# A change to a kernel

A Trainium2 kernel in Tile. Each change is traced through the code before it is run; then its result is given, and at the end why.

## The inputs

From the reference program:

~~~python
D_MODEL = 1024
BATCH = 1
SEQ = 256
DEPTH = 2
DEC_BATCH = 8
DEC_SEQ = 1
PAST_LEN = 2048
PAGE_SIZE = 128
N_EVEN = (DEPTH + 1) // 2
N_ODD = DEPTH // 2
D_FF = 2816
NORM_EPS = 1e-6
Q_BLOCK = 128
NEG_INF = -1e30
GDN_HEADS = 4
GDN_DK = 128
GDN_DV = 128
GDN_QK = GDN_HEADS * GDN_DK
GDN_VW = GDN_HEADS * GDN_DV
GDN_CONV_DIM = 2 * GDN_QK + GDN_VW
CONV_W = 4
GDN_CHUNK = 64
DIFF_HEADS = 4
DIFF_DQK = 64
DIFF_DV = 2 * DIFF_DQK
DIFF_QK = DIFF_HEADS * 2 * DIFF_DQK
DIFF_VW = DIFF_HEADS * DIFF_DV
DIFF_EPS = 1e-5
EVEN_IN = GDN_CONV_DIM + GDN_VW + 2 * GDN_HEADS + 2 * DIFF_QK + DIFF_VW
EVEN_OUT = GDN_VW + DIFF_VW
MLA_HEADS = 8
MLA_NOPE = 128
MLA_ROPE = 64
MLA_V = 128
Q_LORA = 384
KV_LORA = 256
ROPE_THETA = 10000.0
MLA_IN = Q_LORA + KV_LORA + MLA_ROPE
MLA_OUT = MLA_HEADS * MLA_V
MLA_SCALE = (MLA_NOPE + MLA_ROPE) ** -0.5
kernel_name = 'hybrid_gdn_diff_mla_macaron_step'
~~~

The reference program's inputs, by name, type and shape:

~~~text
x_prompt: float32 [1, 256, 1024]
x_sample: float32 [8, 1, 1024]
state_gdn_conv: float32 [1, 8, 3, 1536]
state_gdn_rec: float32 [1, 8, 4, 128, 128]
cache_diff_k: float32 [1, 160, 128, 8, 64]
cache_diff_v: float32 [1, 160, 128, 4, 128]
cache_mla_ckv: float32 [1, 160, 128, 256]
cache_mla_kpe: float32 [1, 160, 128, 64]
page_table: int32 [8, 16]
ffn_norm: float32 [2, 2, 1024]
mix_norm: float32 [2, 1024]
ffn_w_gate: float32 [2, 2, 1024, 2816]
ffn_w_up: float32 [2, 2, 1024, 2816]
ffn_w_down: float32 [2, 2, 2816, 1024]
even_w_in: float32 [1, 1024, 3592]
gdn_conv_w: float32 [1, 4, 1536]
gdn_a_log: float32 [1, 4]
gdn_dt_bias: float32 [1, 4]
gdn_norm: float32 [1, 128]
diff_lambda: float32 [1, 4, 64]
diff_subln: float32 [1, 128]
even_w_out: float32 [1, 1024, 1024]
mla_w_in: float32 [1, 1024, 704]
mla_q_norm: float32 [1, 384]
mla_w_uq: float32 [1, 384, 1536]
mla_kv_norm: float32 [1, 256]
mla_w_ukv: float32 [1, 256, 2048]
mla_w_out: float32 [1, 1024, 1024]
final_norm: float32 [1024]
~~~

## The kernel

This version passes the check below. Parts that the changes do not touch are left out, as marked.

~~~python
import math
from contextlib import ExitStack
import numpy as np
import concourse.bass as bass
import concourse.tile as tile
from concourse import mybir
from concourse._compat import with_exitstack
F32 = mybir.dt.float32
F32R = mybir.dt.float32r
I32 = mybir.dt.int32
AF = mybir.ActivationFunctionType
OP = mybir.AluOpType
AX = mybir.AxisListType
D = 1024
KD = 8
NP = 256
NS = 8
NT = NP + NS
# ... lines 19 to 21 left out
EPS = 1e-6
# ... lines 23 to 32 left out
def _consts0():
# ... lines 34 to 36 left out
    def add(name, a):
        a = np.asarray(a, np.float32).reshape(128, -1)
        off[name] = (sum(c.shape[1] for c in cols), a.shape[1])
        cols.append(a)
# ... lines 41 to 53 left out
    add("mapsel", np.stack([(np.arange(8)[None, :] == 2 * h + (p[:, None] >= 64)) for h in range(4)], 1))
    add("maskH", np.where(p[None, :] % 8 == p[:, None] % 8, 0.0, NEG))
# ... lines 56 to 61 stand in the diff
    add("hmk", np.broadcast_to(shm % 8 == 2 * (shm // 8 % 4) + shm // 64, (128, 128)))
    add("ohb", p[:, None] == r32[None, :] % 8)
# ... lines 64 to 67 left out
    def add(name, a):
        a = np.asarray(a, np.float32).reshape(128, -1)
        off[name] = (sum(c.shape[1] for c in cols), a.shape[1])
        cols.append(a)
# ... lines 72 to 89 left out
for _name, _w in (("ffn", 32), ("mix", 16), ("fin", 8), ("cw", 48), ("dtb", 4), ("alog", 4), ("gn", 1),
                  ("sub", 1), ("qn", 3), ("kvn", 2), ("lam", 256), ("pi", 1)):
# ... lines 92 to 99 stand in the diff
class Clock:
    SEM = 100.0
    def __init__(self):
        self.free = {}
# ... lines 104 to 107 left out
        self.pipe = 0.0
        self.hw = 0.0
        self.last = {}
    def pool(self, pool, bufs):
        clk = self
        class Pool:
            def tile(self, shape, dt, tag="", name="", bufs=bufs):
                t = pool.tile(shape, dt, tag=tag or name, name=name or tag, bufs=bufs)
                ring = clk.rings.setdefault((id(pool), tag or name), [])
                clk.base[t.tensor.name] = max([0.0] + [max(x[4], x[5]) for x in clk.reg.get(ring[-bufs], [])]) if len(ring) >= bufs else 0.0
                ring.append(t.tensor.name)
                clk.nn = getattr(clk, "nn", 0) + 1
                clk.al = getattr(clk, "al", {})
                clk.al.setdefault((id(pool), tag or name), []).append([t.tensor.name, clk.nn, clk.nn, bufs])
                clk.byname = getattr(clk, "byname", {})
                clk.byname[t.tensor.name] = clk.al[(id(pool), tag or name)][-1]
                return t
# ... lines 125 to 134 left out
    def when(self, ap, write):
        n, p0, p1, lo, hi = self.region(ap)
        t = self.base.get(n, 0.0)
        for a in self.reg.get(n, ()):
            if a[0] < p1 and p0 < a[1] and a[2] < hi and lo < a[3]:
                t = max(t, a[4], a[5] if write else 0.0)
        return t
# ... lines 142 to 176 left out
            if "tile_position" in k:
# ... lines 178 to 193 left out
    def note(self, eng, name, a, k):
        out = k["out"] if "out" in k else a[0]
        rest = a if "out" in k else a[1:]
# ... lines 197 to 210 stand in the diff
            if eng != "POOL":
                t = self.hw = max(t, self.hw) + 450.0
            b = 4.0 * self.size(out) * out.shape[0]
            self.pipe = max(self.pipe, t + 700.0) + b / 350.0
# ... lines 215 to 225 left out
    def wrap(self, engine, eng):
        clk = self
# ... lines 228 to 236 left out
    def run(self, threads, done):
        ts = [{"p": i, "g": g, "t": 0.0, "w": None} for i, g in enumerate(threads)]
        while ts:
# ... lines 240 to 243 left out
            now = self.free.get("PE", 0.0)
            can = [t for t in ts if not t["w"]]
            assert can, [t["w"] for t in ts]
# ... lines 247 to 259 stand in the diff
                t["w"] = y
            else:
                t["t"] = y
class Done(dict):
    def __init__(self, clk):
        self.clk = clk
    def add(self, name):
        self[name] = self.clk.seg
@with_exitstack
def hybrid_trunk_kernel(ctx: ExitStack, tc: tile.TileContext, wall, xT, wba, vecs, cst0, cst1, ident_d, convst,
# ... lines 270 to 272 left out
    clk = Clock()
    T, V, S, G, Q = (clk.wrap(e, n) for e, n in ((nc.tensor, "PE"), (nc.vector, "DVE"), (nc.scalar, "ACT"),
                                                 (nc.gpsimd, "POOL"), (nc.sync, "SP")))
    done = Done(clk)
    sb = clk.pool(ctx.enter_context(tc.tile_pool(name="sb", bufs=1)), 1)
# ... lines 278 to 288 stand in the diff
    class Stream:
        def __init__(self):
# ... lines 291 to 330 left out
    def hilo(h, l, src, w=None):
        if w is None:
            S.activation(h, src, AF.Copy)
            V.tensor_tensor(l, src, h.bitcast(F32), OP.subtract)
# ... lines 335 to 351 stand in the diff
    for _ in range(N_RAW):
        W.dma()
    x = sb.tile([128, KD, NT], F32, name="x")
# ... lines 355 to 357 left out
    ident = sb.tile([128, 128], F32, name="ident")
# ... lines 359 to 362 left out
    ones = sb.tile([128, 128], F32, name="ones")
# ... lines 364 to 372 left out
    def new_xw(tags=("xh", "xl"), dt=F32R):
        return tuple(sb.tile([128, KD, NT], dt, tag=t, name="w" + t) for t in tags)
    def sumsq_k(acc, k):
        if k == 0:
            G.tensor_tensor(acc, x[:, 0, :], x[:, 0, :], OP.mult)
        else:
# ... lines 379 to 421 stand in the diff
    state = {}
    def x_update(m, p, scale, xw, wname, woff, acc):
        V.scalar_tensor_tensor(x[:, m, :], p, scale, x[:, m, :], op0=OP.mult, op1=OP.add)
        if xw is not None:
            hilo(xw[0][:, m, :], xw[1][:, m, :], x[:, m, :], vc(wname, woff + m))
        sumsq_k(acc, m)
    def ffn(f, wname, woff, use_next=True):
        xh, xl = state["xw"]
        with tc.tile_pool(name=f"ffn{f}", bufs=1) as ap_:
# ... lines 431 to 434 left out
            rt = rstd_thread(state["acc"], 1.0 / D, EPS, box, "r")
# ... lines 436 to 464 left out
            acc = sb.tile([128, NT], F32, tag="acc", name="acc", bufs=2)
# ... lines 466 to 474 left out
        G.indirect_dma_start(out=out, out_offset=None, in_=src, in_offset=bass.IndirectOffsetOnAxis(ap=ix, axis=0))
# ... lines 476 to 479 left out
    class Loader:
# ... lines 481 to 484 left out
        def add(self, slots):
            self.free += slots
            while self.free and len(self.tiles) < len(self.index):
                slot = self.free.pop(0)
                pool, tag, shape = slot
                t = pool.tile(shape, F32, tag=tag, name=self.name, bufs=1)
                if len(shape) > 2:
                    t = t.rearrange("p a b -> p (a b)")
                t = t[:, 0:self.width]
                src, ix = self.index[len(self.tiles)]
                G.indirect_dma_start(out=t, out_offset=None, in_=src, in_offset=bass.IndirectOffsetOnAxis(ap=ix, axis=0))
                self.tiles.append(t)
                self.slot.append(slot)
                done.add((self.name, len(self.tiles) - 1))
        def release(self, *ns):
            self.add([self.slot[n] for n in ns])
# ... lines 501 to 507 stand in the diff
            yield from load.wait(*part)
            for s in range(n):
                for g in range(4):
# ... lines 511 to 516 stand in the diff
        yield
        t = ps(tag)
        T.transpose(t[:, 0:128], m.to_broadcast([128, 128]), ident)
        mk = small("mk", 128, 1)
        V.tensor_tensor(mk, t[:, 0:128], cc("maskH"), OP.add)
        M = small("tM", 1)
        V.tensor_reduce(M, mk, axis=AX.X, op=OP.max, negate=True)
        sm = small("tsm", 1)
# ... lines 525 to 533 left out
    def weigh(o, pT, load, strips, vs, dv):
        w = dv // 4
        for v, n in enumerate(strips):
            yield from load.wait(n)
            if v == 3:
                for j in range(4):
                    mm(o[32 * j:32 * j + 8, w * j:w * j + w], pT[0:8, 128:136], vs[0:8, w * j:w * j + w], start=False, stop=False,
                       tile_position=(0, 32 * j))
# ... lines 542 to 546 left out
    state["acc"] = sb.tile([128, NT], F32, tag="acc", name="acc", bufs=2)
# ... lines 548 to 568 left out
        V.tensor_reduce(s, t, axis=AX.X, op=OP.add)
# ... lines 570 to 576 left out
    LK = Loader("dk", 1024, [(kpool, ptk[:, i, 4 * b + g:4 * b + g + 1]) for b in range(NS) for i in range(2) for g in range(4)],
# ... lines 578 to 581 left out
    def mixer0():
        with tc.tile_pool(name="m0", bufs=1) as mp_:
            mp = clk.pool(mp_, 1)
            xh, xl = state["xw"]
            box = {}
            rt = rstd_thread(state["acc"], 1.0 / D, EPS, box, "r")
            def c0(name, i=0, n=None):
                o, w = OFF0[name]
                return cst[:, o + i:o + (i + n if n else w)]
            ya, yb = new_xw(("ya", "yb"), F32)
            DQ, DK, DV = ya[:, 0:4, :], ya[:, 4:8, :], yb[:, 0:4, :]
            VT = yb.rearrange("p a b -> p (a b)")[:, 4 * NT:4 * NT + 1024].rearrange("p (b c) -> p b c", b=2)
            S2 = mp.tile([128, 12, NT], F32, name="S2")
            CP = mp.tile([128, 12, 11], F32, name="CP")
            Q0, K0, V0 = S2[:, 0:4, :], S2[:, 4:8, :], S2[:, 8:12, :]
# ... lines 597 to 603 stand in the diff
                    next(rt, None)
                    block(p[:, :NT], xh, xl, range(4, 8), False, True)
                    finish(rt)
# ... lines 607 to 612 left out
                    elif g == "dv":
                        V.tensor_tensor(DV[:, h, :], p[:, :NT], rb, OP.mult)
                    elif g == "z":
# ... lines 616 to 622 stand in the diff
                        r = t1("xr", NT + 3)
                        G.memset(r[:, 0:3], 0.0)
                        V.tensor_tensor(r[:, 3:NT + 3], p[:, :NT], rb, OP.mult)
                        y, t = t1("cv"), t1("ct")
# ... lines 627 to 638 left out
                    if name == "gk3":
# ... lines 640 to 650 left out
                        done.add("ba")
                        yield
                    if name == "gv3":
                        Q.dma_start(o_conv, CP)
# ... lines 655 to 675 stand in the diff
            def g2k(name):
                return mp.tile([128, 512], F32, tag="g2k", name=name, bufs=8)
            def mixed():
                return [[mp.tile([128, 2, NT], F32R, tag="g2k", name="mix", bufs=8) for _ in range(2)] for _ in range(2)]
# ... lines 680 to 684 left out
            def v3(t, a=8):
                return t.rearrange("p (a b) -> p a b", a=a)
            egl = mp.tile([128, 2, 8], F32, name="egl")
            SS = mp.tile([128, 4, 128], F32, name="SS")
            def gdn():
                yield from wait("gk3")
                for base, n0 in ((4, "gk"), (0, "gq")):
                    yield from wait(n0 + "3")
# ... lines 693 to 696 left out
                yield from wait("ba")
                ba = state["ba"]
                bp = ps("pd")
# ... lines 700 to 723 left out
                cp = ps("pd")
# ... lines 725 to 741 left out
                bet8 = beta.rearrange("p t h -> p (t h)")[:, 0:8]
# ... lines 743 to 747 left out
                V.tensor_tensor(v3(dg), c0("E")[:, None, :].to_broadcast([128, 8, 64]),
                                gc[:, :, None].to_broadcast([128, 8, 64]), OP.mult)
                yield
                gr = ps("pd")
                mm(gr, c0("bones"), dg, start=True, stop=True)
                dec = g2k("dec")
                V.tensor_tensor(v3(dec), v3(gr), gc[:, :, None].to_broadcast([128, 8, 64]), OP.subtract)
                V.tensor_scalar(dec, dec, 0.0, None, op0=OP.min)
# ... lines 756 to 781 stand in the diff
                    vp = ps("pd")
                    for h in range(4):
                        T.transpose(vp[:, h * 128:h * 128 + 128], V0[:, h, b * 128:b * 128 + 128], ident)
                    vb = g2k("VB")
                    V.tensor_tensor(v3(vb, 4), v3(vp, 4), vbc[:, 4 * b:4 * b + 4, None].to_broadcast([128, 4, 128]), OP.mult)
                    VB.append(vb)
                done.add("gvp")
                yield
                U, TT, Y = g2k("U"), g2k("TT"), g2k("Y")
                E3 = c0("E")[:, None, :].to_broadcast([128, 8, 64])
# ... lines 792 to 805 stand in the diff
                    V.tensor_tensor(v3(Y), v3(yp), c0(f"M{s}")[:, None, :].to_broadcast([128, 8, 64]), OP.mult)
# ... lines 807 to 817 stand in the diff
                    kp = ps("pd")
                    for h in range(4):
                        T.transpose(kp[:, h * 128:h * 128 + 128], K0[:, h, b * 128:b * 128 + 128], ident)
                    kb, ke = g2k("KB"), g2k("KE")
# ... lines 822 to 825 left out
                for b in range(2):
                    up, wpp = ps("pb"), (ps("pd"), ps("pd"))
# ... lines 828 to 844 left out
                    vp = ps("pb")
# ... lines 846 to 850 left out
                    op_, sp = ps("pd"), ps("pb")
# ... lines 852 to 866 left out
            def gdn_s():
                yield from wait("gb", "gv3")
                KQ = mp.tile([128, 4, 8, 2], F32, name="KQ")
# ... lines 870 to 876 left out
                p = ps("pd")
                mm(p[:, 0:64], ones[0:8, :], gb[0:8, :], start=True, stop=True)
                egs = small("egs", 32, 1)
                S.activation(egs, p[:, 0:32], AF.Exp)
                bes = small("bes", 32, 1)
# ... lines 882 to 887 stand in the diff
                p = ps("pd")
                mm(p[:, 0:32], ones, kq, start=True, stop=True)
                qk = small("qks", 32, 1)
# ... lines 891 to 897 left out
                for b in range(NS):
                    r = rt_[b]
                    p = ps("pd")
# ... lines 901 to 907 left out
                    d = small("gsd", 4)
                    V.tensor_tensor(d, h8(vsv)[:, :, b], av[:, :, 0], OP.subtract)
                    V.tensor_tensor(d, d, h8(bes)[:, :, b], OP.mult)
                    V.tensor_tensor(o, d, h8(qk)[:, :, b], OP.mult)
# ... lines 912 to 927 stand in the diff
                    if b + 1 < NS:
                        rt_[b + 1] = mp.tile([128, 4, 128], F32, tag="rec", name="rec", bufs=1)
                        Q.dma_start(rt_[b + 1], rec[b + 1])
                    yield
                done.add("gdns")
            vsv = small("vsv", 32, 1)
# ... lines 934 to 948 stand in the diff
                    q = QR[gr].rearrange("p s (h b) -> p s h b", h=4)[:, :, :, b:b + 1].to_broadcast([32, 4, 4, 8])
                    V.tensor_tensor(QW[b % 2][gr, :, :, g, :], q, c0("hmk")[gr].rearrange("p (s h m) -> p s h m", s=4, h=4), OP.mult)
            def dpv():
                yield from wait("dq3")
# ... lines 953 to 959 left out
                yield from wait("dk3")
# ... lines 961 to 964 left out
                p = ps("pd")
# ... lines 966 to 970 left out
                yield from wait("dv3")
                Q.dma_start(o_v, DV)
                for b in range(2):
                    p = ps("pd")
# ... lines 975 to 978 left out
                p = ps("pd")
# ... lines 980 to 984 left out
            def diff_p():
                yield from wait("vtok")
                for h in range(4):
                    at = {}
                    for qb in range(2):
                        nk = 128 * (qb + 1)
                        pm = ps("pd"), ps("pd")
# ... lines 992 to 998 stand in the diff
                        mx = small("dmx", 2)
                        V.tensor_reduce(mx, s3, axis=AX.X, op=OP.max, negate=True)
                        sm = small("dsm", 2)
# ... lines 1002 to 1009 left out
                        p = ps("pd")
# ... lines 1011 to 1016 left out
                    p = ps("pd")
                    for qb in range(2):
                        for kb in range(qb + 1):
                            mm(p[:, qb * 128:qb * 128 + 128], VT[:, kb, h * 128:h * 128 + 128], at[qb][:, kb * 128:kb * 128 + 128],
                               start=kb == 0, stop=kb == qb)
                    S.activation(DQ[:, h, 0:NP], p[:, 0:NP], AF.Copy)
# ... lines 1023 to 1043 stand in the diff
                    done.add(("dsc", b))
                    yield
            def diff_v():
                for b in range(NS):
                    yield from wait(("dsc", b), "vtok")
                    r_ = inverse(state["sm", b], c0, "pd")
                    yield from weigh(po, PE_[b % 2][1], LV, range(4 * b, 4 * b + 4), VS, 512)
                    V.tensor_tensor(r_, r_, state["coef"], OP.mult)
# ... lines 1052 to 1066 stand in the diff
                    o = ps("pa")
                    block(o[:, :NT], mh, ml, range(4), True, True)
# ... lines 1069 to 1073 left out
            def post_g():
                yield from wait("gdnp", "gdns", "proj")
                mh, ml = (Halves(t) for t in mixed())
# ... lines 1077 to 1083 stand in the diff
                done.add("outg")
            def post_d():
                yield from wait("diffp", "diffs", "outg")
                mh, ml = (Halves(t) for t in mixed())
                state["mix"] = mh, ml
                def app(i, r):
                    V.scalar_tensor_tensor(DQ[:, i, :], DQ[:, i, :], vc("sub"), r[:, :NT], op0=OP.mult, op1=OP.mult)
                    V.tensor_scalar(DQ[:, i, :], DQ[:, i, :], 1.0 - LAM_INIT, None, op0=OP.mult)
                    hilo(mh[:, i, :], ml[:, i, :], DQ[:, i, :])
                yield from head_norm([DQ[:, i, :] for i in range(4)], 1.0, 1.0 / 128, 1e-5, app)
                h2, l2 = new_xw()
# ... lines 1095 to 1101 stand in the diff
    LK = Loader("mk", 1280, [(kpepool, pt[:, 4 * b + g:4 * b + g + 1]) for b in range(NS) for g in range(4)],
                [(kv1, f"mk{i}", [128, 1280]) for i in range(N_MK)])
    LV = Loader("mv", 1024, [(ckvpool, pt[:, 4 * (NS + b) + g:4 * (NS + b) + g + 1]) for b in range(NS) for g in range(4)],
# ... lines 1105 to 1109 left out
    def mixer1():
        with tc.tile_pool(name="m1", bufs=1) as mp_:
            mp = clk.pool(mp_, 1)
            xh, xl = state["xw"]
            box = {}
            rt = rstd_thread(state["acc"], 1.0 / D, EPS, box, "r")
            def c1(name, i=0, n=None):
                o, w = OFF1[name]
                return cst1_t[:, o + i:o + (i + n if n else w)]
            def v3(t, a):
                return t.rearrange("p (a b) -> p a b", a=a)
# ... lines 1121 to 1182 left out
                    p = ps("pb")
# ... lines 1184 to 1217 left out
            def tok():
                yield from wait("ck")
                for b in range(3):
                    m = 128 if b < 2 else NS
                    p = ps("pd")
                    for j in range(2):
                        T.transpose(p[0:m, j * 128:j * 128 + 128], CK[:, j, b * 128:b * 128 + m], ident)
                    V.tensor_copy(CT[0:m, b, :], p[0:m, 0:256])
                    yield
                done.add("tok")
            def mla_p():
                yield from wait("ql1", "tok")
# ... lines 1230 to 1235 left out
                            p = ps("pd")
# ... lines 1237 to 1257 left out
                                p = ps("pd")
# ... lines 1259 to 1263 left out
                            p = ps("pd")
# ... lines 1265 to 1271 left out
            QW = [mp.tile([128, 10, 4, 8], F32, name=f"QW{i}") for i in range(2)]
            PE_ = [(mp.tile([128, 160], F32, name=f"P{i}"), mp.tile([128, 160], F32, name=f"PT{i}")) for i in range(2)]
            SM = mp.tile([128, 8, 8], F32, name="SM")
            po = pp.tile([128, 512], F32, tag="po", name="po", bufs=1)
            def q_weights(b):
                for g in range(4):
                    gr = slice(32 * g, 32 * g + 32)
                    V.tensor_copy(QW[b % 2][gr, :, g, :], QR[gr, :, :, b])
# ... lines 1280 to 1283 left out
            def q_rope():
                yield from wait("qp")
                quarters(lambda s, gr: (QR[gr, 8 + s % 2, s // 2::2, :], QP[32 * s:32 * s + 32, :, NP:NT]))
            def mla_s():
                for a in QW:
                    G.memset(a, 0.0)
                for a, _ in PE_:
                    G.memset(a[:, 136:160], 0.0)
                V.memset(po, 0.0)
                for i in range(2):
# ... lines 1294 to 1301 stand in the diff
                    pr = small("mpr", 64, 2).rearrange("p (b h) -> p b h", b=8)
                    for i in range(2):
                        V.tensor_tensor(pr[:, :, 4 * i:4 * i + 4], QLt[i][:, j::2, NP:NT].rearrange("p h b -> p b h"),
                                        CK[:, j, NP:NT, None].to_broadcast([128, 8, 4]), OP.mult)
# ... lines 1306 to 1310 left out
                mm(fp[0:32, 0:64], ones[:, 0:32], pr.rearrange("p b h -> p (b h)"), start=False, stop=True)
                fs = small("mfs", 64, 1).rearrange("p (b h) -> p b h", b=8)
                V.tensor_tensor(fs[0:32], fq, c1("selhM")[0:32, None, :].to_broadcast([32, 8, 8]), OP.mult)
                sf = small("msf", 8, 1)
# ... lines 1315 to 1332 stand in the diff
                    r_ = inverse(state["sm", b], c1, "pb")
                    yield from weigh(po, PE_[b % 2][1], LV, range(4 * b, 4 * b + 4), CT[:, 2, :], 256)
                    wsel = small("twsel", 8)
                    V.tensor_scalar(wsel, c1("selhM"), r_, None, op0=OP.mult)
                    oc = t1("moc")
                    S.activation(oc[:, 0:256], po[:, 0:256], AF.Copy)
                    done.add(("mpv", b))
                    yield
                    cp = ps("pb")
                    for j in range(2):
                        mm(cp[:, 8 * j:8 * j + 8], oc[:, j * 128:j * 128 + 128], wsel, start=True, stop=True)
                    for i in range(2):
                        V.tensor_copy(QLt[i][:, :, NP + b].rearrange("p (h c) -> p c h", c=2),
                                      cp[:, 0:16].rearrange("p (c h) -> p c h", c=2)[:, :, 4 * i:4 * i + 4])
                    yield
                done.add("ms")
            def tail():
                yield from wait("mp", "ms")
                oh, ol = new_xw()
                for h in range(8):
                    ch = mp.tile([128, 2, NT], F32R, tag="ch", name="ch", bufs=2)
                    cl = mp.tile([128, 2, NT], F32R, tag="cl", name="cl", bufs=2)
                    hilo(ch, cl, QLt[h // 4][:, 2 * (h % 4):2 * (h % 4) + 2, :])
                    p = ps("pa")
                    block(p[:, :NT], ch, cl, range(2), True, True)
                    S.activation(oh[:, h, :], p[:, :NT], AF.Copy)
                    V.tensor_tensor(ol[:, h, :], p[:, :NT], oh[:, h, :].bitcast(F32), OP.subtract)
                    yield
                h2, l2 = new_xw(("ya", "yb"))
                acc = sb.tile([128, NT], F32, tag="acc", name="acc", bufs=2)
                for m in range(KD):
                    p = ps("pa")
                    block(p[:, :NT], oh, ol, range(KD), True, True)
# ... lines 1366 to 1372 stand in the diff
    finish(rstd_thread(state["acc"], 1.0 / D, EPS, box, "r"))
    for k in range(KD):
# ... lines 1375 to 1381 left out
def _pack(inp):
    f = np.float32
    out = []
    gate, up, down = inp["ffn_w_gate"], inp["ffn_w_up"], inp["ffn_w_down"]
# ... lines 1386 to 1454 left out
def kernel(**inputs):
# ... lines 1456 to 1461 left out
    for name, a in lay.items():
        arrays[f"in_{name}_dram"] = a
# ... lines 1464 to 1470 stand in the diff
    def feat(a):
        return a.transpose(2, 1, 0).reshape(a.shape[2], -1)
# ... lines 1473 to 1483 left out
~~~

## The check

Each version is built for the chip and then run in the instruction-level simulator with its race detector on. The run must end, and the outputs must be finite and agree with the reference within bounds. A version can fail by a data race, a semaphore race, a deadlock, NaN or inf, wrong values, a read of memory that it has not written, or a refusal by the build. The simulator fills memory that was never written with NaN and refuses most reads of bytes that still belong to an earlier tile. Tile gives a tile its slot at its first write; tiles of one tag take their slots in the order in which the code first writes them, while other ready work may be reordered; a deadlock over slots is found when the kernel is built. The race detector takes semaphore waits and drains, with what follows from them, as order. Queue order serves between TensorE's matmuls and transposes, except in the row-tile case below; on another engine it does not order a compute instruction's write after an earlier compute instruction's read, whatever the distance. It also counts as data races, when nothing orders them, two engines on one PSUM bank and 32-partition quadrant, reads included; two matmuls from different row tiles of one tiling mode into one bank and quadrant; and two Pool instructions in which different Q7 cores both read or both write the same 16 partitions, the cores being counted from each operand's start partition. A wait on an engine's compute instruction covers its earlier compute instructions. Most reads of SBUF or PSUM bytes last written under another tensor's name are refused, padding included.

## Change 1, to the kernel above

~~~diff
--- before.py
+++ after.py
@@ -56,6 +56,8 @@
     add("selH", p[None, :] % 8 == p[:, None] % 8)
     add("selhM", (p[:, None] % 32 < 8) & ((p[:, None] % 32) // 2 == np.arange(4)[None, :]))
     add("odd", np.stack([p % 2 == 0, p % 2 == 1], 1))
+    add("oh", np.broadcast_to(np.arange(63)[None, :] == 31, (128, 63)))
+    add("h4", p[:, None] % 4 == np.arange(4)[None, :])
     b = np.arange(64)
     add("selfm", np.where((b[None, :] // 8 == b[None, :] % 8) & (p[:, None] < 8), 0.0, NEG))
     shm = np.arange(128)
@@ -92,8 +94,7 @@
     VOFF[_name] = (_n, _w)
     _n += _w
 NV = _n
-WIN = [n + str(h) for a, b in (("dq", "gk"), ("dk", "gq"), ("dv", "gv")) for h in range(4) for n in (a, b)]
-WIN += ["z0", "z1", "z2", "z3"]
+WIN = [n + str(h) for n in ("dq", "dk", "dv", "gk", "gq", "gv", "z") for h in range(4)]
 N_BLOCKS = 352 + 176 + 224 + 64 + 2 * (352 + 176) + 56 + 48 + 16 + 16 + 64 + 352 + 176
 B_M0 = 352 + 176
 N_UNITS = (N_BLOCKS + 15) // 16
@@ -197,14 +198,10 @@
         ins = [x for x in list(rest) + [v for q, v in k.items() if q not in ("out", "accum_out")] if self.tracked(x)]
         outs = [x for x in (out, k.get("accum_out")) if self.tracked(x)]
         t = self.free.get(eng, 0.0)
-        t0=t; c=None
         for x in ins:
-            w = self.when(x, False) + self.SEM
-            if w>t: t=w; c=x.tensor.name+' r'
+            t = max(t, self.when(x, False) + self.SEM)
         for x in outs:
-            w = self.when(x, True) + (0.0 if eng == "PE" == self.last.get(x.tensor.name) else self.SEM)
-            if w>t: t=w; c=x.tensor.name+' w'
-        if eng=='PE' and c and hasattr(self,'why'): self.why.append((c,t-t0))
+            t = max(t, self.when(x, True) + (0.0 if eng == "PE" == self.last.get(x.tensor.name) else self.SEM))
         if "dma_start" in name:
             t += 1040.0 if eng == "POOL" else 60.0
             self.free[eng] = t
@@ -247,13 +244,11 @@
             ready = [t for t in can if t["t"] <= now]
             t = min(ready, key=lambda t: t["p"]) if ready else min(can, key=lambda t: t["t"])
             self.seg = 0.0
-            self.lg = getattr(self,'lg',[]); b0=dict(self.free); nm=getattr(t['g'],'__name__','?'); rt=t['t']; self.why=[]
             try:
                 y = next(t["g"])
             except StopIteration:
                 ts.remove(t)
                 continue
-            self.lg.append((f"{b0.get('PE',0)/1e3:8.2f} -> {self.free.get('PE',0)/1e3:8.2f} dve {self.free.get('DVE',0)/1e3:8.2f} act {self.free.get('ACT',0)/1e3:8.2f} pool {self.free.get('POOL',0)/1e3:8.2f} {nm:8s} rdy {rt/1e3:8.2f}", [(a,round(w/1e3,2)) for a,w in self.why if w>300], y if isinstance(y,tuple) else ''))
             if y is None:
                 t["t"] = self.seg
             elif isinstance(y, tuple):
@@ -278,11 +273,11 @@
     wp = clk.pool(ctx.enter_context(tc.tile_pool(name="wp", bufs=1)), 1)
     tmp = clk.pool(ctx.enter_context(tc.tile_pool(name="tmp", bufs=6)), 6)
     pp = clk.pool(ctx.enter_context(tc.tile_pool(name="pp", bufs=2, space=bass.MemoryType.PSUM)), 2)
-    ctx.enter_context(tc.manual_schedule())
+    ctx.enter_context(tc.manual_schedule(engines={mybir.EngineType.Pool}))
     def ps(tag):
         return pp.tile([128, 512], F32, tag=tag, name=tag)
-    def t1(name="t1", w=NT):
-        return tmp.tile([128, w], F32, tag="t1", name=name)
+    def t1(name="t1", w=NT, dt=F32):
+        return tmp.tile([128, w], dt, tag="t1", name=name)
     def small(name, w, bufs=3):
         return sb.tile([128, w], F32, tag="sm_" + name, name=name, bufs=bufs)
     mm = T.matmul
@@ -335,17 +330,17 @@
         else:
             S.activation(h, src, AF.Copy, scale=w)
             V.scalar_tensor_tensor(l, src, w, h.bitcast(F32), op0=OP.mult, op1=OP.subtract)
-    def rsqrt(src, w):
-        xi = sb.tile([128, w], I32, tag=f"rsi{w}", name="rsi", bufs=2)
+    def rsqrt(src, w, np_=128):
+        xi = sb.tile([128, w], I32, tag=f"rsi{w}", name="rsi", bufs=2)[0:np_]
         V.tensor_scalar(xi, src.bitcast(I32), 1, None, op0=OP.logical_shift_right)
-        yi = sb.tile([128, w], I32, tag=f"rsj{w}", name="rsj", bufs=2)
+        yi = sb.tile([128, w], I32, tag=f"rsj{w}", name="rsj", bufs=2)[0:np_]
         V.tensor_scalar(yi, xi, -1.0, MAGIC, op0=OP.mult, op1=OP.add)
         y = yi.bitcast(F32)
-        a = sb.tile([128, w], F32, tag=f"rsa{w}", name="rsa", bufs=2)
+        a = sb.tile([128, w], F32, tag=f"rsa{w}", name="rsa", bufs=2)[0:np_]
         for _ in range(3):
             V.scalar_tensor_tensor(a, y, -0.5, y, op0=OP.mult, op1=OP.mult)
             V.tensor_tensor(a, a, src, OP.mult)
-            yn = sb.tile([128, w], F32, tag=f"rsy{w}", name="rsy", bufs=3)
+            yn = sb.tile([128, w], F32, tag=f"rsy{w}", name="rsy", bufs=3)[0:np_]
             V.scalar_tensor_tensor(yn, a, 1.5, y, op0=OP.add, op1=OP.mult)
             y = yn
         return y
@@ -379,43 +374,51 @@
             q = t1("sq")
             G.tensor_tensor(q, x[:, k, :], x[:, k, :], OP.mult)
             G.tensor_tensor(acc, acc, q, OP.add)
-    def col_sums(n, accs, ss, scale, eps):
+    ny = sb.tile([128, 9, 32], F32, name="ny")
+    G.memset(ny, 0.0)
+    first2 = sb.tile([128, 128], F32R, name="first2")
+    V.memset(first2.bitcast(F32), 0.0)
+    for i in range(4):
+        V.memset(first2[32 * i:32 * i + 2].bitcast(F32), 1.0)
+    def norm_rows(n, squares, scale, eps):
+        m = 32 * n
         c = ps("pd")
-        for i, a in enumerate(accs):
-            for t in range(3):
-                m = 128 if t < 2 else NS
-                mm(c[0:m, t * n + i:t * n + i + 1], a[:, t * 128:t * 128 + m], ones[:, 0:1], start=True, stop=True)
-        V.tensor_scalar(ss[:, 0:2, :], c[:, 0:2 * n].rearrange("p (t n) -> p t n", t=2), scale, eps, op0=OP.mult, op1=OP.add)
-        V.tensor_scalar(ss[0:NS, 2, :], c[0:NS, 2 * n:3 * n], scale, eps, op0=OP.mult, op1=OP.add)
-    def rows(out, col):
-        for t in range(3):
-            m = 128 if t < 2 else NS
-            T.transpose(out[:, t * 128:t * 128 + m], col(t)[0:m].to_broadcast([m, 128]), ident[0:m, 0:m])
+        for i, a in enumerate(squares):
+            mm(c[32 * i:32 * i + 32, 0:NT], ones[:, 0:32], a, start=True, stop=True, tile_position=(0, 32 * i))
+        nss = t1("nss", 288)
+        V.memset(nss[0:m, NT:288], 1.0)
+        V.tensor_scalar(nss[0:m, 0:NT], c[0:m, 0:NT], scale, eps, op0=OP.mult, op1=OP.add)
+        tr = t1("ntr", 288)
+        V.transpose(tr[0:m], nss[0:m])
+        yield
+        y = rsqrt(tr[0:m].rearrange("p (a b) -> p a b", b=32)[:, :, 0], 9, m)
+        V.tensor_copy(ny[0:m, :, 0].bitcast(F32R), y)
+        V.tensor_tensor(ny[0:m, :, 1].bitcast(F32R), y, ny[0:m, :, 0], OP.subtract)
+        yq = t1("nyq", 288)
+        V.transpose(yq[0:m], ny[0:m].rearrange("p a b -> p (a b)"))
+        yr = sb.tile([128, NT], F32R, tag="nyr", name="nyr", bufs=1)
+        S.activation(yr[0:m], yq[0:m, 0:NT], AF.Copy)
+        yield
+        return yr
+    def spread(out, yr, i):
+        r = slice(32 * i, 32 * i + 32)
+        mm(out[:, 0:NT], first2[r], yr[r], start=True, stop=True, tile_position=(32 * i, 0))
     def rstd_thread(acc, scale, eps, box, key, mul=None):
-        ss = sb.tile([128, 3, 1], F32, tag="ss1", name="ss1", bufs=2)
-        V.memset(ss, 1.0)
         yield
-        col_sums(1, [acc], ss, scale, eps)
-        yield
-        y = rsqrt(ss.rearrange("p t n -> p (t n)"), 3)
-        yield
+        yr = yield from norm_rows(1, [acc], scale, eps)
         r = ps("pd")
-        rows(r, lambda t: y[:, t:t + 1])
+        spread(r, yr, 0)
         rb = sb.tile([128, NT], F32, tag="rstdb", name="rstdb", bufs=2)
         S.activation(rb, r[:, :NT], AF.Copy, scale=1.0 if mul is None else mul)
         box[key] = rb
         yield
     def run(*threads):
         clk.run(threads, done)
-        [print(*x) for x in clk.lg]; clk.lg.clear(); print('EST', {k: round(v/1e3,1) for k,v in clk.free.items()}, 'pipe', clk.pipe/1e3)
     def wait(*names):
         yield names
     def flow(gen):
-        def f():
-            for y in gen:
-                yield y if y is not None else 0.0
-        g=f(); g.__name__=gen.__name__
-        return g
+        for y in gen:
+            yield y if y is not None else 0.0
     def finish(g):
         for _ in g:
             pass
@@ -501,7 +504,7 @@
         def wait(self, *ns):
             yield tuple((self.name, n) for n in ns)
             yield max(clk.when(self.tiles[n], False) for n in ns)
-    def scores(b, w, load, parts, SM, cc, tag, P, pT):
+    def scores(b, w, load, parts, SM, ready, cc, tag, P, pT):
         n = w.shape[1] // len(parts)
         sp = pp.tile([128, 512], F32, tag="pc", name="pc", bufs=1)
         for i, part in enumerate(parts):
@@ -511,6 +514,7 @@
                     mm(sp[32 * g:32 * g + 32, 0:128], w[:, n * i + s, :], load.tiles[part[g]][:, s * 128:s * 128 + 128],
                        start=i + s == 0, stop=n * i + s == w.shape[1] - 1, tile_position=(0, 32 * g))
             load.release(*part)
+        yield from wait(ready)
         mm(sp[:, 128:136], ident, SM[:, b, :], start=True, stop=True)
         m = small("tm", 1)
         V.tensor_reduce(m, sp[:, 0:136], axis=AX.X, op=OP.max)
@@ -597,7 +601,7 @@
             def proj():
                 for name in WIN:
                     if name == "z0":
-                        yield from wait("gdnv")
+                        yield from wait("vtok")
                     p = ps("pa")
                     block(p[:, :NT], xh, xl, range(0, 4), True, False)
                     yield
@@ -616,7 +620,7 @@
                         a, t = t1("zr"), t1("zt")
                         V.tensor_tensor(a, p[:, :NT], rb, OP.mult)
                         S.activation(t, a, AF.Tanh, scale=0.5)
-                        V.scalar_tensor_tensor(V0[:, h, :], t, 1.0, a, op0=OP.add, op1=OP.mult)
+                        V.scalar_tensor_tensor(DV[:, h, :], t, 1.0, a, op0=OP.add, op1=OP.mult)
                     else:
                         i = {"gq": 0, "gk": 4, "gv": 8}[g] + h
                         w = vc("cw", 4 * i, 4)
@@ -655,21 +659,16 @@
                 done.add("proj")
                 LV.add([(sb, t, [128, KD, NT]) for t in ("xh", "xl")])
             def head_norm(blk, sqs, scale, eps, apply):
-                n = len(blk)
-                ss = sb.tile([128, 3, n], F32, tag=f"ss{n}", name="ssn", bufs=2)
-                G.memset(ss, 1.0)
-                def squares():
-                    for a in blk:
-                        t = t1("hsq")
-                        S.activation(t, a, AF.Square, scale=sqs)
-                        yield t
-                col_sums(n, squares(), ss, scale, eps)
-                yield
-                y = rsqrt(ss.rearrange("p t n -> p (t n)"), 3 * n)
-                yield
-                for i in range(n):
+                sq = []
+                for a in blk:
+                    t = t1("hsq")
+                    S.activation(t, a, AF.Square, scale=sqs)
+                    sq.append(t)
+                yield
+                yr = yield from norm_rows(len(blk), sq, scale, eps)
+                for i in range(len(blk)):
                     r = ps("pd")
-                    rows(r, lambda t: y[:, t * n + i:t * n + i + 1])
+                    spread(r, yr, i)
                     apply(i, r)
                     yield
             g2n = [0]
@@ -756,26 +755,31 @@
                 S.activation(dec, dec, AF.Exp)
                 V.tensor_tensor(v3(dec), v3(dec), c0("MI")[:, None, :].to_broadcast([128, 8, 64]), OP.mult)
                 yield
-                lp, apm = ps("pb"), ps("pb")
+                db = g2k("db")
+                V.tensor_tensor(v3(db), c0("E")[:, None, :].to_broadcast([128, 8, 64]),
+                                bet8[:, :, None].to_broadcast([128, 8, 64]), OP.mult)
+                gr = ps("pd")
+                mm(gr, c0("bones"), db, start=True, stop=True)
+                V.tensor_tensor(db, gr, dec, OP.mult)
+                yield
+                LT, AT = g2k("LT"), g2k("AT")
+                for b in range(2):
+                    p = ps("pb")
+                    for h in range(4):
+                        for r in range(2):
+                            c = b * 128 + r * 64
+                            mm(p[r * 64:r * 64 + 64, h * 128:h * 128 + 128].rearrange("p (i t) -> p i t", i=2), K0[:, h, c:c + 64],
+                               S2.rearrange("p (i h) t -> p i h t", i=3)[:, 0:2, h, c:c + 64], start=True, stop=True)
+                    for i, (o, d) in enumerate(((AT, dec), (LT, db))):
+                        V.tensor_tensor(o.rearrange("p (b h t) -> p b h t", b=2, h=4)[:, b], p.rearrange("p (h i t) -> p h i t", h=4, i=2)[:, :, i],
+                                        d.rearrange("p (b h t) -> p b h t", b=2, h=4)[:, b], OP.mult)
+                    yield
                 for h in range(4):
-                    br = ps("pd")
                     er = ps("pd")
                     for b in range(2):
-                        T.transpose(br[:, b * 128:b * 128 + 128], bet8[:, 4 * b + h:4 * b + h + 1].to_broadcast([128, 128]), ident)
                         T.transpose(er[:, b * 128:b * 128 + 128], eg[:, 4 * b + h:4 * b + h + 1].to_broadcast([128, 128]), ident)
-                    kb = t1("kb")
-                    V.tensor_tensor(kb[:, :NP], K0[:, h, :NP], br[:, :NP], OP.mult)
-                    for b in range(2):
-                        for r in range(2):
-                            c = b * 128 + r * 64
-                            o = (4 * b + h) * 64
-                            mm(lp[r * 64:r * 64 + 64, o:o + 64], K0[:, h, c:c + 64], kb[:, c:c + 64], start=True, stop=True)
-                            mm(apm[r * 64:r * 64 + 64, o:o + 64], K0[:, h, c:c + 64], Q0[:, h, c:c + 64], start=True, stop=True)
                     V.tensor_tensor(Q0[:, h, :NP], Q0[:, h, :NP], er[:, :NP], OP.mult)
                     yield
-                LT, AT = g2k("LT"), g2k("AT")
-                V.tensor_tensor(LT, lp, dec, OP.mult)
-                V.tensor_tensor(AT, apm, dec, OP.mult)
                 yield from wait("gv3")
                 VB = []
                 for b in range(2):
@@ -792,14 +796,12 @@
                 V.tensor_tensor(v3(Y), v3(LT), c0("M1T")[:, None, :].to_broadcast([128, 8, 64]), OP.mult)
                 V.tensor_tensor(v3(U), E3, v3(Y), OP.subtract)
                 yield
-                tp = ps("pb")
+                V.transpose(TT, U)
+                yield
                 def each(f):
                     for hb in range(8):
                         for r in range(2):
                             f(slice(r * 64, r * 64 + 64), slice(hb * 64, hb * 64 + 64))
-                each(lambda r, c: mm(tp[r, c], U[r, c], c0("E")[r, :], start=True, stop=True))
-                S.activation(TT, tp, AF.Copy)
-                yield
                 for s in (2, 4, 8, 16, 32):
                     yp = ps("pb")
                     each(lambda r, c: mm(yp[r, c], LT[r, c], TT[r, c], start=True, stop=True))
@@ -807,11 +809,9 @@
                     yield
                     up = ps("pb")
                     each(lambda r, c: mm(up[r, c], Y[r, c], U[r, c], start=True, stop=True))
+                    V.tensor_tensor(U, U, up, OP.subtract)
                     if s < 32:
-                        tp = ps("pd")
-                        each(lambda r, c: mm(tp[r, c], U[r, c], Y[r, c], start=True, stop=True))
-                        V.tensor_tensor(TT, TT, tp, OP.subtract)
-                    V.tensor_tensor(U, U, up, OP.subtract)
+                        V.transpose(TT, U)
                     yield
                 KB, KE = [], []
                 for b in range(2):
@@ -882,6 +882,12 @@
                 V.tensor_copy(bes, p[:, 32:64])
                 V.tensor_copy(KQ[:, :, :, 0], K0[:, :, NP:NT])
                 V.tensor_copy(KQ[:, :, :, 1], Q0[:, :, NP:NT])
+                kc = small("gkc", 96, 1).rearrange("p (b i h) -> p b i h", b=8, i=3)
+                kt = KQ[:, :, :, 0].rearrange("p h b -> p b h")
+                V.tensor_copy(kc[:, :, 0, :].bitcast(F32R), kt)
+                V.tensor_tensor(kc[:, :, 2, :].bitcast(F32R), kt, kc[:, :, 0, :], OP.subtract)
+                V.tensor_copy(kc[:, :, 1, :], kc[:, :, 0, :])
+                kc = kc.rearrange("p b i h -> p b (i h)")
                 kq = small("kqp", 32, 1)
                 V.tensor_tensor(kq.rearrange("p (h b) -> p h b", h=4), K0[:, :, NP:NT], Q0[:, :, NP:NT], OP.mult)
                 yield
@@ -912,16 +918,20 @@
                     V.tensor_tensor(Q0[:, :, NP + b], o, av[:, :, 1], OP.add)
                     yield
                     p = ps("pd")
-                    T.transpose(p[0:4, 0:128], d, ident)
-                    T.transpose(p[0:4, 128:256], KQ[:, :, b, 0], ident)
-                    dk = t1("gdk")
-                    V.tensor_copy(dk[0:4, 0:256], p[0:4, 0:256])
-                    dx = mp.tile([4, 4, 128], F32, tag="gsdx", name="gsdx", bufs=1)
-                    V.tensor_tensor(dx, dk[0:4, None, 0:128].to_broadcast([4, 4, 128]),
-                                    ident[0:4, 0:4, None].to_broadcast([4, 4, 128]), OP.mult)
+                    dc = small("gdc", 12)
+                    V.tensor_copy(dc[:, 0:4].bitcast(F32R), d)
+                    V.tensor_tensor(dc[:, 4:8].bitcast(F32R), d, dc[:, 0:4], OP.subtract)
+                    V.tensor_copy(dc[:, 8:12], dc[:, 0:4])
+                    T.transpose(p[0:12, 0:128], dc, ident)
+                    T.transpose(p[0:12, 128:256], kc[:, b, :], ident)
+                    dk = t1("gdk", 256, F32R)
+                    V.tensor_copy(dk[0:12], p[0:12, 0:256])
+                    dx = mp.tile([12, 4, 128], F32R, tag="gsdx", name="gsdx", bufs=1)
+                    V.tensor_tensor(dx, dk[0:12, None, 0:128].bitcast(F32).to_broadcast([12, 4, 128]),
+                                    c0("h4")[0:12, :, None].to_broadcast([12, 4, 128]), OP.mult)
                     yield
                     p = ps("pd")
-                    mm(p, dk[0:4, 128:256], dx, start=True, stop=True)
+                    mm(p, dk[0:12, 128:256], dx, start=True, stop=True)
                     G.tensor_tensor(r, r, e[:, :, None].to_broadcast([128, 4, 128]), OP.mult)
                     V.tensor_tensor(r, r, v3(p, 4), OP.add)
                     G.dma_start(o_recs[b], r)
@@ -934,15 +944,14 @@
             def gdn_v():
                 yield from wait("gv3")
                 V.tensor_scalar(vsv.rearrange("p (h b) -> p h b", h=4), V0[:, :, NP:NT], 0.5, None, op0=OP.mult)
-                yield from wait("gvp")
-                done.add("gdnv")
             VS = mp.tile([8, 512], F32, name="VS")
             SM = mp.tile([128, 8, 8], F32, name="SM")
             QSV = mp.tile([128, 4, 8], F32, name="QSV")
             QR = mp.tile([128, 4, 32], F32, name="QR")
-            QW = [mp.tile([128, 4, 4, 4, 8], F32, name=f"QW{i}") for i in range(2)]
+            QW = [mp.tile([128, 4, 4, 4, 8], F32, name="QW")] * 2
             PE_ = [(mp.tile([128, 160], F32, name=f"P{i}"), mp.tile([128, 160], F32, name=f"PT{i}")) for i in range(2)]
             po = pp.tile([128, 512], F32, tag="po", name="po", bufs=1)
+            AO = mp.tile([128, 128], F32, name="AO")
             def q_weights(b):
                 for g in range(4):
                     gr = slice(32 * g, 32 * g + 32)
@@ -992,7 +1001,7 @@
                         for m in range(2):
                             mr = slice(m * 64, m * 64 + 64)
                             mm(pm[m][:, 0:nk], DQ[mr, h, qb * 128:qb * 128 + 128], DK[mr, h, 0:nk], start=True, stop=True)
-                        s = mp.tile([128, 512], F32, tag="dps", name="dps", bufs=2)
+                        s = mp.tile([128, 512], F32, tag="dps", name="dps", bufs=1)
                         s3 = s[:, 0:2 * nk].rearrange("p (m k) -> p m k", m=2)
                         for m in range(2):
                             V.tensor_tensor(s3[:, m, :], pm[m][:, 0:nk], c0("causal")[:, 256 - nk:256], OP.add)
@@ -1023,21 +1032,20 @@
                     yield
                 done.add("diffp")
             def diff_s():
-                for a in QW:
-                    G.memset(a, 0.0)
+                G.memset(QW[0], 0.0)
                 for a, _ in PE_:
                     G.memset(a[:, 136:160], 0.0)
                 V.memset(po, 0.0)
                 coef = small("coef", 1, 1)
                 V.scalar_tensor_tensor(coef, c0("odd", 1, 1), lamn, c0("odd", 0, 1), op0=OP.mult, op1=OP.add)
                 state["coef"] = coef
-                yield from wait("qs", "self")
+                yield from wait("qs")
                 for b in range(NS):
                     P, pT = PE_[b % 2]
                     if b > 1:
                         yield from wait(("dpv", b - 2))
                     sm = yield from scores(b, QW[b % 2].rearrange("p s h g m -> p (s h) (g m)"), LK,
-                                           [range(8 * b + i, 8 * b + i + 4) for i in (0, 4)], SM, c0, "pd", P, pT)
+                                           [range(8 * b + i, 8 * b + i + 4) for i in (0, 4)], SM, "self", c0, "pd", P, pT)
                     state["sm", b] = sm
                     if b + 1 < NS:
                         q_weights(b + 1)
@@ -1052,15 +1060,24 @@
                     wsel = small("wsel", 4)
                     V.tensor_scalar(wsel, c0("selhM"), r_, None, op0=OP.mult)
                     ob = mp.tile([128, 512], F32, tag="fob", name="ob", bufs=1)
-                    S.activation(ob, po, AF.Copy)
+                    V.tensor_tensor(ob.rearrange("p (h f) -> p h f", h=4), po.rearrange("p (h f) -> p h f", h=4),
+                                    wsel[:, :, None].to_broadcast([128, 4, 128]), OP.mult)
                     done.add(("dpv", b))
                     yield
                     p = ps("pd")
                     for h in range(4):
-                        mm(p[:, h:h + 1], ob[:, h * 128:h * 128 + 128], wsel[:, h:h + 1], start=True, stop=True)
-                    V.tensor_copy(DQ[:, :, NP + b], p[:, 0:4])
-                    yield
+                        mm(p[32 * h:32 * h + 32, 0:128], c0("oh", 31 - b, 32), ob[:, h * 128:h * 128 + 128], start=True, stop=True,
+                           tile_position=(0, 32 * h))
+                    if b == 0:
+                        V.tensor_copy(AO, p[:, 0:128])
+                    else:
+                        V.tensor_tensor(AO, AO, p[:, 0:128], OP.add)
+                    yield
+                p = ps("pd")
+                T.transpose(p[:, 0:128], AO, ident)
+                V.tensor_copy(DQ[:, :, NP:NT], p[:, 0:128].rearrange("p (h b) -> p h b", h=4)[:, :, 0:8])
                 done.add("diffs")
+                yield
             def out_half(kh, xw, acc):
                 mh, ml = state["mix"]
                 for m in range(KD):
@@ -1077,7 +1094,7 @@
                 state["mix"] = mh, ml
                 def app(i, r):
                     V.scalar_tensor_tensor(Q0[:, i, :], Q0[:, i, :], vc("gn"), r[:, :NT], op0=OP.mult, op1=OP.mult)
-                    V.scalar_tensor_tensor(Q0[:, i, :], Q0[:, i, :], 0.5, V0[:, i, :], op0=OP.mult, op1=OP.mult)
+                    V.scalar_tensor_tensor(Q0[:, i, :], Q0[:, i, :], 0.5, DV[:, i, :], op0=OP.mult, op1=OP.mult)
                     hilo(mh[:, i, :], ml[:, i, :], Q0[:, i, :])
                 yield from head_norm([Q0[:, i, :] for i in range(4)], 1.0, 1.0 / 128, EPS, app)
                 yield from out_half(0, None, None)
@@ -1095,7 +1112,7 @@
                 acc = sb.tile([128, NT], F32, tag="acc", name="acc", bufs=2)
                 yield from out_half(1, (h2, l2), acc)
                 state["xw"], state["acc"] = (h2, l2), acc
-            run(diff_v(), diff_s(), dpv(), gdn(), gdn_v(), flow(proj()), post_g(), diff_p(), gdn_s(), post_d())
+            run(gdn(), gdn_s(), diff_v(), diff_s(), dpv(), gdn_v(), flow(proj()), post_g(), diff_p(), post_d())
     mixer0()
     kvp.close()
     kv1 = clk.pool(ctx.enter_context(tc.tile_pool(name="kv1", bufs=1)), 1)
@@ -1294,8 +1311,21 @@
                     yield from wait(f"ql{i}")
                     quarters(lambda s, gr: (QR[gr, s:8:4, 4 * i:4 * i + 4, :],
                                             QLt[i][32 * s:32 * s + 32, :, NP:NT].rearrange("p (h c) b -> p c h b", c=2)))
-                yield from wait("qp", "tok")
+                yield from wait("qp")
                 q_weights(0)
+                for b in range(NS):
+                    P, pT = PE_[b % 2]
+                    if b > 1:
+                        yield from wait(("mpv", b - 2))
+                    sm = yield from scores(b, QW[b % 2].rearrange("p s g h -> p s (g h)"), LK,
+                                           [range(4 * b, 4 * b + 4)], SM, "mself", c1, "pb", P, pT)
+                    state["sm", b] = sm
+                    if b + 1 < NS:
+                        q_weights(b + 1)
+                    done.add(("msc", b))
+                    yield
+            def mla_self():
+                yield from wait("ql0", "ql1", "qp", "ck")
                 fp = ps("pb")
                 fq = fp[0:32, 0:64].rearrange("p (b h) -> p b h", b=8)
                 for j in range(2):
@@ -1315,18 +1345,8 @@
                 V.tensor_reduce(sf[0:32, :], fs[0:32], axis=AX.X, op=OP.add)
                 V.tensor_copy(SM, c1("selfm").rearrange("p (b c) -> p b c", b=8))
                 V.tensor_tensor(SM[0:32], SM[0:32], sf[0:32, None, :].to_broadcast([32, 8, 8]), OP.add)
-                yield
-                for b in range(NS):
-                    P, pT = PE_[b % 2]
-                    if b > 1:
-                        yield from wait(("mpv", b - 2))
-                    sm = yield from scores(b, QW[b % 2].rearrange("p s g h -> p s (g h)"), LK,
-                                           [range(4 * b, 4 * b + 4)], SM, c1, "pb", P, pT)
-                    state["sm", b] = sm
-                    if b + 1 < NS:
-                        q_weights(b + 1)
-                    done.add(("msc", b))
-                    yield
+                done.add("mself")
+                yield
             def mla_v():
                 for b in range(NS):
                     yield from wait(("msc", b), "tok")
@@ -1366,7 +1386,7 @@
                     x_update(m, p[:, :NT], 1.0, (h2, l2), "ffn", 24, acc)
                     yield
                 state["xw"], state["acc"] = (h2, l2), acc
-            run(mla_v(), mla_s(), tok(), q_rope(), mla_p(), flow(bulk1()), flow(tail()))
+            run(mla_v(), mla_s(), tok(), q_rope(), mla_self(), mla_p(), flow(bulk1()), flow(tail()))
     mixer1()
     run(flow(ffn(3, "fin", 0, use_next=False)))
     box = {}
@@ -1464,7 +1484,7 @@
         args.append(nc.dram_tensor(f"in_{name}_dram", a.shape, mybir.dt.from_np(a.dtype), kind="ExternalInput").ap())
     for name, shape in _OUTS:
         args.append(nc.dram_tensor(f"out_{name}_dram", shape, F32, kind="ExternalOutput").ap())
-    with tile.TileContext(nc) as tc:
+    with tile.TileContext(nc, schedule_with_timeline_sim=True) as tc:
         hybrid_trunk_kernel(tc, *args)
     r = _run(nc, [arrays], core_ids=[0])
     o = {name: r.results[0][f"out_{name}_dram"] for name, _ in _OUTS}
~~~

### Trace

1. Hunks in order.
 - `_consts0`: adds "oh" (63 columns) and "h4" (4 columns).
 - `WIN`: dq, dk, dv, gk, gq, gv, z, each 0–3.
 - `note`, `Clock.run`, `run`, `flow`: debug bookkeeping dropped.
 - `manual_schedule(engines={Pool})`; `t1` gains a dtype; `rsqrt` gains `np_`.
 - `col_sums`/`rows` replaced by `norm_rows`/`spread`, with `ny`, `first2`, tag `nyr` and PSUM tag pd.
 - `scores` waits on `ready` before the SM matmul.
 - `proj`: z waits "vtok" and writes `DV`.
 - `head_norm` uses the new norm.
 - `gdn`: `db`, merged K·[Q,K] products, `V.transpose(TT, U)`.
 - `gdn_s`: `gkc`, `gdc`, 12-row outer product.
 - `gdn_v` shortened; one `QW`; `AO`; dps bufs 1.
 - `diff_s` waits "qs"; `diff_v` gathers in `AO`; `post_g` reads `DV`; thread order changes.
 - `mla_s` split into `mla_s` and `mla_self`.
 - `TileContext(..., schedule_with_timeline_sim=True)`.

2. Constants. `np.arange(63)[None, :] == 31` broadcast to (128, 63) passes `reshape(128, -1)`. `c0("oh", 31 - b, 32)` takes columns 31-b to 62-b, so the one sits at relative column b: b=0 gives 31..62, b=7 gives 24..55. All lie inside 63. "h4" is [128, 4].

3. `norm_rows`, n=4. The four matmuls write `c[32i:32i+32, 0:264]` at `tile_position=(0, 32 * i)` with K=128. They are column tiles in four different quadrants, and the PSUM page of the Trainium skill has `start` clear only the bank × quadrants written, so none disturbs another. Each quadrant holds 32 equal rows. `nss` is 264 columns plus the memset of 264:288, so all 9 blocks of 32 are written.

4. Is a 32×32-block transpose enough here? `tr[32i+a, 32b+j] = nss[32i+j, 32b+a]`; column 0 of each block gives token 32b+a on partition a. `rsqrt` runs on [m, 9]. `ny[..., 0]` gets the rounded value and `ny[..., 1]` the rest; columns 2..31 hold zero from `G.memset(ny, 0.0)`. The second transpose puts high in row 32i, low in row 32i+1, and zero below. `first2` has ones in exactly those two rows, so `spread` yields high+low on all 128 partitions. For n=1, m=32 only row group 0 is read, and it is written.

5. Row tiles in `spread`: i=0..3 use rows 32i and each writes a whole bank. Could two meet in one bank? Consecutive i take different pd slots. i=2 takes a slot only after the reader of the earlier tile, which itself waited for its matmul. That chain goes through DVE, so an order exists.

6. `nyr` has bufs=1 and `ny` is shared. Two norms in flight: everything from the `ny` writes to `yr` is one segment without a yield, so no second norm can slip between the `ny` write and its transpose. A second `yr` would wait for the first's spreads. `gdn` does gk then gq in sequence, and `post_d` waits "outg", so printed uses do not overlap. The yield count of `rstd_thread` is 1+2+1, as many as before, so users that step it with `next` see the same length.

7. t1, 6 slots: `head_norm` now holds four `hsq` tiles over a yield. `proj` may then write xr, cv and ct, of which the second needs `hsq0`'s slot, since `ba` is live too. Its release is the `c` matmul, which needs only a pd slot and the squares. PE, DVE and ACT are no longer pinned, so that matmul can go ahead. Only Pool is in order: could `G.memset(r[:, 0:3], 0.0)` block something this release needs? A pd reader that depends on Pool is `gdn_s`'s `V.tensor_tensor(r, r, v3(p, 4), OP.add)`. `gdn_s` waits "gv3", by which time every xr is written. No cycle closes there.

8. z into `DV`. Who still reads `DV`? `o_v`'s DMA, the VT transposes and, by position, the VS transpose in `dpv`. The line adding "vtok" is left out; `diff_v` waits "vtok" before using `VS`, which implies VS precedes it. `dpv` needs only dq, dk, dv, which now come first in `WIN`, so `wait("vtok")` in `proj` can be met. `post_g` reads `DV` after "proj". VT starts at 4*NT, clear of `DV`.

9. `gdn` products. S2 as (i h), i=3: i=0 is Q0, i=1 is K0. The output slice of 128 columns is (i t), so i=0 is KᵀQ and i=1 KᵀK. `enumerate(((AT, dec), (LT, db)))` pairs them correctly. `db` after "bones" is β of column t in the same half, times `dec`: the same as the former `kb` product. r=0 and r=1 write different quadrants. Scaling of Q0 by `er` now follows all products, so AT sees unscaled Q0.

10. The suspicious line: `V.transpose(TT, U)` transposes 32×32 blocks only (VectorE page), while the U blocks are 64×64. Start: U = E − Y with M1T, nonzero inside 2×2 blocks. After s=2, blocks of 4; after s=16, blocks of 32. The transpose runs for `s < 32`, so the last one sees blocks of 32, whose off-diagonal parts are zero. After s=32 none is made. The results equal the old update TT − UᵀY.

11. g2k, 8 slots: db dies at the LT product. At Y the live tiles are LT, AT, VB×2, U, TT, Y, seven. KB and KE then use the room of LT, TT and Y as before. The extra tile is gone by then.

12. `gdn_s`. `dc` = (hi, lo, hi) of d; `kc` = (hi, hi, lo) of k; the row sum gives hi·hi + lo·hi + hi·lo. Row 4i+h is selected by `h4[p] = p % 4`. `kc`, `dc`, `dk[0:12]` and `dx` are all fully written before reading. `dk` and `dx` are F32R on both sides of the matmul. `first2` is set through an F32 view with 0 and 1, exact in either type; whether the builder minds the view is not printed.

13. `diff_v`. `ob` = po × wsel per head, with one PSUM input. Four column tiles write rows 32h..32h+31, row b nonzero. b=0 copies all 128 rows of `AO`, b=1..7 add. The transposed `p[:, 32h+b]`, first 8, lands in `DQ[:, :, NP:NT]`. `QW[0]` is `QW[1]`; `q_weights(1)` follows `scores(0)`'s matmuls and touches the same nonzero places, so the zeros remain.

14. `scores` holds pc (bufs 1) while waiting "self" or "mself". Those come from `dpv` (pd) and `mla_self` (pb), neither using pc. In `mla_self`, `QLt[..., NP:NT]` is read before `mla_v` overwrites it, since ("msc", 0) lies behind "mself". Lines 1306–1310 are left out but moved unchanged.

15. Space: about 4.5 KB is added and about 4 KB removed in mixer0; outside it, a few KB in `sb`. The total cannot be formed from the printed lines.

16. Weighing: no certain fault was found. Remaining risks are the freer scheduling with shared slots, the `first2` view and space. The riskiest new access is the blockwise `V.transpose(TT, U)`, closed by `if s < 32:`. Forecast: the version should pass.

Verdict before the run: it passes the check (chance of passing: 80 in 100).

### Result

The version passed the check.

## Why change 1 passed

A near version was refused by the build:

~~~text
AssertionError: memset: ap has dtype dt.float32r, which MEMSET cannot write (the compiler back end fails NEFF generation with NCC_IXCG864, an ISA check); memset a float32 bitcast of the access pattern instead, ap.bitcast(dt.float32), which fills it with the constant's float32 bits (a float32r matmul truncates the low 12 mantissa bits of whatever the tile holds)
  line 1488, in kernel: hybrid_trunk_kernel(tc, *args)
  line 380, in hybrid_trunk_kernel: V.memset(first2, 0.0)
  line 229, in call: r = f(*a, **k)
~~~

From that version to this one:

~~~diff
--- before.py
+++ after.py
@@ -378,7 +378,7 @@
     G.memset(ny, 0.0)
     first2 = sb.tile([128, 128], F32R, name="first2")
-    V.memset(first2, 0.0)
+    V.memset(first2.bitcast(F32), 0.0)
     for i in range(4):
-        V.memset(first2[32 * i:32 * i + 2], 1.0)
+        V.memset(first2[32 * i:32 * i + 2].bitcast(F32), 1.0)
     def norm_rows(n, squares, scale, eps):
         m = 32 * n
~~~

The near version broke at `first2`, a float32r tile that must hold exact zeros and ones before `spread` uses it as stationary operand. The near version wrote it with `V.memset(first2, 0.0)`. The build stopped there: "ap has dtype dt.float32r, which MEMSET cannot write". The two differing memset lines are the only difference between the versions; the second, with 1.0, was never reached in that run.

The deciding rule comes from the message, not from a skill page: a memset may not have a float32r access pattern, but may fill the same bytes through `ap.bitcast(dt.float32)`. The printed lines `V.memset(first2.bitcast(F32), 0.0)` and `V.memset(first2[32 * i:32 * i + 2].bitcast(F32), 1.0)` do that. The message adds that a float32r matmul truncates the low 12 mantissa bits; 0.0 and 1.0 have zeros there, so nothing is lost.

The values are right too. After the second block transpose, row 32i holds the high part, row 32i+1 the low part, and the other 30 rows zero from `G.memset(ny, 0.0)`. The ones in rows 32i and 32i+1 add the two.

`V.transpose(TT, U)`, which works on 32×32 blocks only, stays exact because `if s < 32:` makes the last one after s=16.

On a chip. No chip run of this version is shown, and a pass in the simulator leaves that open.

The trace in hindsight. The forecast was right. Steps 3, 4 and 10 carried it: the norm layout and the block transpose recount correctly.

Step 15 is false: "about 4.5 KB is added and about 4 KB removed in mixer0". The pool `mp` gains only `AO`, 128 × 4 = 512 bytes per partition, and loses 2048 for one `QW` and 2048 for one `dps` buffer.

Step 5 is loose in two details. `out[:, 0:NT]` covers 264 of a bank's 512 columns, so `spread` does not write "a whole bank", and the `yield` after each `apply` in `head_norm` lets another thread take a pd tile, so consecutive i need not get different slots; the order through the earlier tile's reader holds either way.

Step 12 left open whether the builder "minds the view"; the runs settle that it wants the view for a memset. Step 16 kept that doubt but named the transpose as riskiest.

Step 7 guessed that engines other than Pool are freed by `manual_schedule`. Steps 8, 10 and 14 lean on left-out lines for "vtok", `M1T` and "self". The pass settles space and slots for the build.

To carry over. When a change adds a float32r tile filled by memset, check that each memset writes it through a float32 bitcast and that the constant survives the truncation of the low 12 mantissa bits.
